# A change to a kernel

A Trainium2 kernel in Tile. Each change is traced through the code before it is run; then its result is given, and at the end why.

## The inputs

From the reference program:

~~~python
D_MODEL = 1024
BATCH = 1
SEQ = 1024
DEPTH = 1
PLE_DIM = 256
NORM_EPS = 1e-6
S5_WIDTH = 512
S5_GROUP = 16
S5_GROUPS = S5_WIDTH // S5_GROUP
S5_STATE = 64
S5_DT_MIN = 1e-3
S5_DT_MAX = 1e-1
LRU_WIDTH = 1280
LRU_HEADS = 10
LRU_HEAD_DIM = LRU_WIDTH // LRU_HEADS
LRU_C = 8.0
CONV_WIDTH = 4
IN_SPLITS = (
    S5_WIDTH,
    2 * S5_WIDTH,
    2 * S5_WIDTH + LRU_WIDTH,
    2 * S5_WIDTH + 2 * LRU_WIDTH,
    2 * S5_WIDTH + 2 * LRU_WIDTH + D_MODEL,
)
IN_COLS = 2 * S5_WIDTH + 2 * LRU_WIDTH + 2 * D_MODEL
kernel_name = 'hybrid_s5_rglru_gated_parallel'
~~~

The reference program's inputs, by name, type and shape:

~~~text
x: float32 [1, 1024, 1024]
p: float32 [1, 1, 1024, 256]
g_pre: float32 [1, 1024]
w_in: float32 [1, 1024, 5632]
s5_a_re: float32 [1, 32, 64]
s5_a_im: float32 [1, 32, 64]
s5_log_dt: float32 [1, 32]
s5_b_re: float32 [1, 32, 64, 16]
s5_b_im: float32 [1, 32, 64, 16]
s5_c_re: float32 [1, 32, 16, 64]
s5_c_im: float32 [1, 32, 16, 64]
s5_d: float32 [1, 512]
w_glu: float32 [1, 512, 1024]
w_bs: float32 [1, 512, 1024]
conv_w: float32 [1, 4, 1280]
conv_b: float32 [1, 1280]
lru_w_a: float32 [1, 10, 128, 128]
lru_b_a: float32 [1, 1280]
lru_w_x: float32 [1, 10, 128, 128]
lru_b_x: float32 [1, 1280]
lru_lambda: float32 [1, 1280]
w_bl: float32 [1, 1280, 1024]
w_out: float32 [1, 1024, 1024]
g_post: float32 [1, 1024]
w_ple: float32 [1, 256, 1024]
w_ple_gate: float32 [1, 1024, 1024]
~~~

## The kernel

This version passes the check below. Parts that the changes do not touch are left out, as marked.

~~~python
import math
from contextlib import ExitStack
import concourse.bass as bass
import concourse.tile as tile
from concourse import mybir
from concourse._compat import with_exitstack
from concourse.masks import make_identity
F32 = mybir.dt.float32
F32R = mybir.dt.float32r
I32 = mybir.dt.int32
AF = mybir.ActivationFunctionType
ALU = mybir.AluOpType
PSUM = bass.MemoryType.PSUM
DRAM = bass.MemoryType.DRAM
P = 128
NT = 1024
HT = 512
ND = 8
NS = 4
NL = 10
# ... lines 21 to 29 left out
def weight_plan():
    blocks, quads = [], []
    def chunk(names):
        first = len(blocks)
        blocks.extend(names)
        return (first, len(names))
    def cut(c):
        for o in range(0, c[1], 4):
            quads.append(("plain", c, o, min(4, c[1] - o)))
    def col(name, m, ks):
        return [(name, k, m) for k in ks]
    def plain(names):
        for o in range(0, len(names), 8):
            cut(chunk(names[o:o + 8]))
    for m in range(0, ND, 2):
        plain(col("w_ple", m, range(2)) + col("w_ple", m + 1, range(2)))
    lo, hi = range(4), range(4, ND)
    plain(col("w_in", 0, lo) + col("w_in", 1, lo))
    plain(col("w_in", 2, lo) + col("w_in", 0, hi))
    plain(col("w_in", 1, hi) + col("w_in", 2, hi))
    plain(col("w_in", 3, range(ND)))
    for m in (*range(36, 44), *range(28, 36), 4, 5):
        plain(col("w_in", m, range(ND)))
    def gated(m, head):
        c = chunk(col("w_in", m, range(ND)))
        quads.append(("plain", c, 0, 4))
        if head >= 0:
            plain([("w_a", head, 0), ("w_x", head, 0)])
        quads.append(("plain", c, 4, 4))
    for m in range(NL):
        gated(8 + m, m - 1)
# ... lines 61 to 76 stand in the diff
        cut(chunk(col("w_out", m, ks) + col("w_out", m + 2, ks)))
    for m, ks in ((0, lo), (4, lo), (0, hi)):
        outs(m, ks)
    for m in range(0, ND, 2):
        c0, c1 = (chunk(col("w_out", m + i, range(ND))) for i in range(2))
        quads.extend((part, c0, c1, 4) for part in ("O2", "S3", "S1", "O4" if m else "S4"))
    for m, ks in ((1, hi), (5, hi), (4, hi)):
        outs(m, ks)
    cs = [chunk(col("w_ple_gate", m, range(ND))) for m in range(ND)]
    for h in range(2):
        if not h:
            for ks in (lo, hi):
                cut(chunk(col("w_ple_gate", 0, ks) + col("w_ple_gate", 1, ks)))
        for c in cs[0 if h else 2:]:
            cut(c)
    return blocks, quads
BLOCKS, QUADS = weight_plan()
FIRST = ("O2",)
def chunk_users():
    last, begun = {}, {}
    for i, q in enumerate(QUADS):
        for c in q[1:2] if q[0] == "plain" else q[1:3]:
            if q[0] in FIRST or q[0] == "plain" and q[2] == 0:
# ... lines 100 to 103 left out
class Weights:
# ... lines 105 to 107 left out
    def __init__(self, ctx, tc, src):
        self.nc = tc.nc
        self.src = src
        self.rawp = ctx.enter_context(tc.tile_pool(name="wraw", bufs=self.RAW))
        self.tmp = ctx.enter_context(tc.tile_pool(name="wtmp", bufs=1))
        self.ring = ctx.enter_context(tc.tile_pool(name="wring", bufs=self.RING))
# ... lines 114 to 122 left out
    def load(self, c):
        if c[1] == 2:
            t = self.tmp.tile([P, 2 * P], F32, tag="rawg", name=f"wraw{self.loads}")
# ... lines 126 to 128 left out
        self.nc.sync.dma_start(t[:, :c[1] * P], self.src[:, c[0] * P:(c[0] + c[1]) * P])
        return t
    def fetch(self, upto):
        while self.fetched <= min(upto, len(QUADS) - 1):
            q = QUADS[self.fetched]
            need = 2 if q[0] in FIRST else 1 if q[0] == "plain" and q[2] == 0 else 0
# ... lines 135 to 138 left out
            for c in q[1:1 + need]:
                live.append(LAST[self.fetched, c])
                self.raws[c] = self.load(c)
            self.fetched += 1
    def sum(self, upto):
        G = self.nc.gpsimd
        while len(self.ready) <= min(upto, len(QUADS) - 1):
# ... lines 146 to 149 left out
            if q[0] == "O2" and len(self.done) < i:
                return
            def add(name, a, b, op, into=None):
                if into is None:
                    s[name] = self.tmp.tile([P, HT], F32, tag=name, name=f"w{name}_{i}")
# ... lines 155 to 157 left out
            if q[0] == "plain":
                _, c, o, n = q
                self.ready.append((self.raws[c][:, o * P:(o + n) * P], n))
                continue
            if q[0] in FIRST:
                r0, r1 = (self.raws[c] for c in q[1:3])
                s.update(A11=r0[:, :HT], A12=r0[:, HT:], A21=r1[:, :HT], A22=r1[:, HT:])
            if q[0] == "O2":
                self.lows(i)
                add("S1", "A21", "A22", ALU.add)
                add("S2", "S1", "A11", ALU.subtract)
            if q[0] in ("S4", "O4"):
                add("S4", "A12", "S2", ALU.subtract, "S2")
            if q[0] == "S3":
                add("S3", "A11", "A21", ALU.subtract, "A21")
            self.ready.append((s[q[0].replace("O", "S")], 4))
    def make(self, upto):
        nc = self.nc
        while len(self.done) <= min(upto, len(QUADS) - 1):
            i = len(self.done)
            self.sum(i)
            src, n = self.ready[i]
            t = self.ring.tile([P, 2, 4, P], F32R, tag="q", name=f"wq{i}")
            hi = t[:, 0].rearrange("p b m -> p (b m)")[:, :n * P]
            lo = t[:, 1].rearrange("p b m -> p (b m)")[:, :n * P]
            nc.scalar.activation(hi, src, AF.Copy)
            q = QUADS[i]
            if q[0] == "plain" and BLOCKS[q[1][0]][0] in self.BY_DMA:
                nc.scalar.activation(lo, src, AF.Copy, scale=-1.0)
                nc.gpsimd.dma_start(lo.bitcast(F32), src, accum_op=ALU.add)
            else:
                self.owed.append((i, lo, src, hi))
            self.done.append(t)
    def lows(self, upto):
        while self.owed and self.owed[0][0] <= upto:
            _, lo, src, hi = self.owed.pop(0)
            self.nc.vector.tensor_tensor(lo, src, hi.bitcast(F32), ALU.subtract)
    def next(self):
        self.make(self.pos)
        self.lows(self.pos)
        t = self.done[self.pos]
        n = QUADS[self.pos][3]
        self.pos += 1
        return [(t[:, 0, b, :], t[:, 1, b, :]) for b in range(n)]
    def ahead(self, held=1):
        n = self.pos + self.RING - 1 - held
        self.make(n)
        self.lows(n - 1)
        self.fetch(n + 8)
        self.sum(n + 2)
@with_exitstack
def tile_hybrid_trunk(
    ctx: ExitStack,
    tc: tile.TileContext,
    x: bass.AP,
    p: bass.AP,
    w: bass.AP,
    cpar: bass.AP,
    spar: bass.AP,
    out: bass.AP,
):
    nc = tc.nc
    V, S, G, T = nc.vector, nc.scalar, nc.gpsimd, nc.tensor
    const = ctx.enter_context(tc.tile_pool(name="const", bufs=1))
    dram = ctx.enter_context(tc.tile_pool(name="dram", bufs=1, space=DRAM))
    px = ctx.enter_context(tc.tile_pool(name="px", bufs=2, space=PSUM))
    wide_ctx = ExitStack()
    pw2 = wide_ctx.enter_context(tc.tile_pool(name="pw2", bufs=3, space=PSUM))
    W = Weights(ctx, tc, w)
    pages = ctx.enter_context(tc.tile_pool(name="pages", bufs=1))
    page_pool = {i: pages for i in range(14)}
    def page(i, name, dt=F32R):
        return page_pool[i].tile([P, 2 * NT], dt, tag=f"pg{i}", name=name)
    ple_d = dram.tile([ND, P, NT], F32, name="ple_d")
    sgl_d = dram.tile([ND, P, NT], F32, name="sgl_d")
# ... lines 233 to 239 stand in the diff
        t = const.tile(shape, dt, name=name)
        if value is not None:
            V.memset(t, value)
        return t
    ones = cst([P, P], "ones", 1.0)
    ident = cst([P, P], "ident")
    make_identity(nc, ident)
    halfpi = cst([P, 1], "halfpi", math.pi / 2)
    cp_t = cst([P, sum(n for _, n in CPAR)], "cp_t")
    sp8 = cst([P, NL], "sp8")
    nsp8 = cst([P, NL], "nsp8")
    cp = {}
    o = 0
    for nm, n in CPAR:
        cp[nm] = cp_t[:, o:o + n]
        o += n
    gpre, gpost, conv_w, conv_b, b_a, b_x = (
        cp[n] for n in ("g_pre", "g_post", "conv_w", "conv_b", "b_a", "b_x"))
    HALF = [slice(0, HT), slice(HT, NT)]
    def split(hi, lo, src, eng=None):
        S.activation(hi, src, AF.Copy)
        (eng or V).tensor_tensor(lo, src, hi.bitcast(F32), ALU.subtract)
    def three(ps, wb, xb, start, stop, more=False):
        (wh, wl), (xh, xl) = wb, xb
        T.matmul(ps, wh, xh, start=start, stop=False, skip_group_check=more)
        T.matmul(ps, wh, xl, start=False, stop=False, skip_group_check=more)
# ... lines 266 to 272 stand in the diff
        for g in list(bg):
            if next(g, bg) is bg:
                bg.remove(g)
    def drain():
        while bg:
            tick()
    def plain(nk, rhs, name, halves=(0, 1), wblocks=None):
        ps = {h: bank(f"ps_{name}_{h}") for h in halves}
        k = 0
        while k < nk:
            if wblocks is None:
                W.ahead()
            for wb in (wblocks or W.next()):
                for h in halves:
                    three(ps[h], wb, rhs(k, h), k == 0, k == nk - 1)
                k += 1
            if wblocks is None:
                tick()
        return ps
    def two(nk, rhs, name, pre=lambda k: None, ps=None):
        if ps is None:
            ps = [[bank(f"ps_{name}{t}_{h}") for h in range(2)] for t in range(2)]
        for k0 in range(0, nk, 4):
            wb = W.next()
            if k0 + 4 <= nk:
                wb += W.next()
            n = len(wb) // 2
            for k in range(k0, k0 + n):
                pre(k)
                if k % 2 == 0:
                    W.ahead(2)
                for t in range(2):
                    for h in range(2):
                        three(ps[t][h], wb[t * n + k - k0], rhs(k, h), k == 0, k == nk - 1)
                tick()
        return ps
    def rows(rhs, name, nk=ND, between=lambda q: False):
        ps = wide(f"ps_{name}")
        k, held = 0, 1
        while k < nk:
            W.ahead(held)
            for wb in W.next():
                for h in range(2):
                    three(ps[:, HALF[h]], wb, rhs(k, h), k == 0, k == nk - 1)
                k += 1
                if k % 2 == 0:
                    tick()
            held = 1 + bool(between(k // 4 - 1))
        return ps
    def tok_rstd(v, ssqs, n, name, res, diag):
        nch = n // P
        ps = px.tile([P, HT], F32, tag="px", name=f"pst_{name}")
        for c in range(nch):
            for j, ssq in enumerate(ssqs):
# ... lines 327 to 330 left out
        V.tensor_scalar(var, ps[:, :nch], 1.0 / (ND * P), EPS, ALU.mult, ALU.add)
        S.activation(sd, var, AF.Sqrt)
# ... lines 333 to 341 left out
        for h in range(n // HT):
            pb = px.tile([P, HT], F32, tag="px", name=f"psb_{name}_{h}")
            for c in range(4):
                T.matmul(pb[:, c * P:(c + 1) * P], ones, diag[:, 4 * h + c, :], start=True, stop=True)
            res.append(pb)
        yield
    def pexp(take, src, n):
        x0, kf, q, e, m1 = (take(n) for _ in range(5))
        si = take(n).bitcast(I32)
        V.tensor_scalar(x0, src, -87.3, 89.0, ALU.max, ALU.min)
# ... lines 352 to 354 left out
        V.tensor_scalar(kf, kf, MAGIC, None, ALU.subtract)
# ... lines 356 to 370 left out
        V.tensor_scalar(q, sc, 0.5, None, ALU.subtract)
# ... lines 372 to 378 left out
    def weave(*gens):
        gens = list(gens)
        while gens:
            for g in list(gens):
                if next(g, weave) is weave:
                    gens.remove(g)
            yield
    def quarter(t):
        return t.rearrange("p (k n) -> p k n", n=HT)
    tc.swap_default_side()
    s5x = ExitStack()
    sk = s5x.enter_context(tc.tile_pool(name="sk", bufs=1))
    pctx = ExitStack()
    prob = pctx.enter_context(tc.tile_pool(name="prob", bufs=1))
    pro = pctx.enter_context(tc.tile_pool(name="pro", bufs=1))
    x_half = [pool.tile([P, 4, NT], F32, name=f"xt{i}") for i, pool in enumerate((pro, prob))]
    def xt(k, s=slice(0, NT)):
        return x_half[k // 4][:, k % 4, s]
    def two_rows(i, name, dt=F32):
        return page(i, name, dt).rearrange("p (k n) -> p k n", k=2)
# ... lines 399 to 403 left out
    scratch = page(8, "scratch", F32)
# ... lines 405 to 407 left out
    braw = page(7, "braw", F32)
    ET = mybir.EngineType
    ctx.enter_context(tc.manual_schedule(engines={ET.PE, ET.DVE, ET.Activation, ET.Pool}))
# ... lines 411 to 422 left out
    warm = px.tile([P, HT], F32, tag="px", name="warm")
    for _ in range(10):
        T.matmul(warm[:, :P], ones, ones, start=True, stop=True)
    def load_x(ks):
        for k in ks:
            nc.sync.dma_start(xt(k), x[k * P:(k + 1) * P, :])
    W.fetch(0)
    for k in range(2):
        for h in range(2):
            nc.sync.dma_start(pf[:, k, HALF[h]], p[k * P:(k + 1) * P, HALF[h]])
    load_x(range(0, 3))
    W.fetch(1)
    load_x(range(3, 6))
    W.fetch(2)
    load_x(range(6, 8))
    nc.sync.dma_start(cp_t, cpar)
    W.fetch(3)
    nc.sync.dma_start(pt, spar[:, :NPT])
    W.fetch(4)
    def weights(upto):
        W.make(upto)
        W.lows(upto)
    S.activation(nsp8[:, 0:1], halfpi, AF.Sqrt)
    weights(0)
    for k in range(2):
        for h in range(2):
            split(p_hi[:, k, HALF[h]], p_lo[:, k, HALF[h]], pf[:, k, HALF[h]])
# ... lines 450 to 453 left out
    def s5_params():
        used = [NPT]
        def take(n):
            used[0] += n
            assert used[0] <= 2 * NT
# ... lines 459 to 513 left out
        V.tensor_scalar(kq, kq, MAGIC, None, ALU.subtract)
# ... lines 515 to 517 left out
        S.activation(sn, ph, AF.Sin, scale=0.5)
        S.activation(cs, ph, AF.Sin, scale=-0.5, bias=halfpi)
# ... lines 520 to 562 left out
        def wide(t, sign):
            if sign:
                s_ = take(32)
                G.tensor_tensor(s_, t, sgn.to_broadcast([P, 32]), ALU.mult)
                t = s_
            return t.unsqueeze(2).to_broadcast([P, 32, 16])
# ... lines 569 to 600 left out
    def hplain(k, h):
        hi, lo = hq[f"B{1 + k // 4}{1 + h}"]
        return hi[:, k % 4, :], lo[:, k % 4, :]
    def h_hi(k):
        for h in range(2):
            xs = xt(k, HALF[h])
            V.scalar_tensor_tensor(xs, xs, gpre[:, k:k + 1], rb[h], ALU.mult, ALU.mult)
            S.activation(hplain(k, h)[0], xs, AF.Copy)
    def h_lo(k):
        for h in range(2):
            hi, lo = hplain(k, h)
# ... lines 612 to 616 left out
    def evict(m):
        sb = ple_sb[m // 2][:, m % 2]
        S.activation(sb, rows_ps[m], AF.Copy)
# ... lines 620 to 629 left out
    for m in range(ND):
        if m % 2 == 0:
            wb = W.next()
        ps = wide(f"ps_ple{m}")
        rows_ps.append(ps)
        for k in range(2):
            for h in range(2):
                three(ps[:, HALF[h]], wb[2 * (m % 2) + k], (p_hi[:, k, HALF[h]], p_lo[:, k, HALF[h]]), k == 0, k == 1)
            if k == 0 and m == 7:
                next(stats)
        if m == 5:
            next(stats)
            next(stats)
# ... lines 643 to 648 left out
        W.fetch(9)
    h_pages((("B11", 0), ("B12", 10)))
# ... lines 651 to 656 left out
    S.activation(d_skip, pt[:16, NPT - 32:], AF.Copy)
    def u_half(m, h, ps, up):
        up = up.rearrange("p (j k) -> p j k", j=8)
        S.activation(up.rearrange("p j k -> p k j"), ps.rearrange("p (k j) -> p k j", j=8), AF.Copy)
        nc.sync.dma_start(u_d[m].rearrange("g c j k -> (g c) j k")[:, :, 64 * h:64 * h + 64], up)
    ups = quarter(page(9, "ups", F32))
    us = [wide(f"ps_u{t}") for t in range(3)]
    wbs = [W.next() for _ in range(3)]
    def u_col(t, k, wb):
        for h in range(2):
            three(us[t][:, HALF[h]], wb[k % 4], hplain(k, h), k == 0, k == ND - 1)
    for k in range(4):
        if k == 2:
            h_pages((("B21", 4), ("B22", 12)))
        if k:
            h_hi(k + 1)
            h_lo(k)
            W.make(6 + k)
            W.lows(5 + k)
# ... lines 676 to 680 left out
    W.lows(9)
    h_lo(7)
    bg.append(prep_all(7))
    for t in range(3):
        wb = W.next()
        for k in range(4, ND):
            u_col(t, k, wb)
            if k % 2:
                W.ahead()
                tick()
        for h in range(2):
            up = ups[:, 2 * t + h, :] if t < 2 else pro.tile([P, HT], F32, tag=f"up{h}", name=f"up{h}")
            u_half(t, h, us[t][:, HALF[h]], up)
    pctx.close()
    ev = s5x.enter_context(tc.tile_pool(name="ev", bufs=2))
    wk = s5x.enter_context(tc.tile_pool(name="wk", bufs=1))
# ... lines 697 to 702 left out
    def s5_table(hb):
        i0 = 2 * hb
        tt = wk.tile([P, 2, 2, P], F32, tag="tt", name=f"tt{hb}", bufs=2)
# ... lines 706 to 709 left out
        for m in range(7):
# ... lines 711 to 713 left out
            src = tt[:, :, :, 0:n]
            dst = tt[:, :, :, n:2 * n]
            V.tensor_tensor(dst, src, er, ALU.mult)
            V.tensor_tensor(sb[:, :, :, :n], src, ei, ALU.mult)
            V.tensor_tensor(dst[:, 0], dst[:, 0], sb[:, 1, :, :n], ALU.subtract)
# ... lines 719 to 723 left out
    def s5_out_weights(hb):
        if hb == 0:
            G.tensor_tensor(cc[:, 0], cc[:, 0], sgn.to_broadcast([P, 512]), ALU.mult)
        ca = wk.tile([P, 4, 9, 16], F32, tag="ca", name=f"ca{hb}", bufs=2)
# ... lines 728 to 730 left out
        c1, c2 = (t[:, 4 * hb:4 * hb + 4, :].unsqueeze(2).to_broadcast([P, 4, 9, 16]) for t in (c_1, c_2))
        G.tensor_tensor(ca, pr, c1, ALU.mult)
        G.tensor_tensor(t9, pi, c2, ALU.mult)
        G.tensor_tensor(ca, ca, t9, ALU.subtract)
    def s5_main(hb, table, before):
        b, i0, g0 = hb // 2, 2 * hb, 4 * (hb % 2)
# ... lines 737 to 746 left out
        V.tensor_tensor(wt, wt, wu, ALU.subtract)
# ... lines 748 to 758 left out
        nc.sync.dma_start(U, u_d[b][g0:g0 + 4].rearrange("g c j k -> (c j) g k"))
        ps = px.tile([P, HT], F32, tag="px", name=f"pwin{hb}")
# ... lines 761 to 763 left out
        S.activation(win.rearrange("p g n -> p (g n)"), ps, AF.Copy)
        yield
        kt = wk.tile([P, 576], F32, tag="kt", name=f"kt{hb}")[:16, :HT].rearrange("p (g m) -> p g m", g=4)
        ps = px.tile([P, HT], F32, tag="px", name=f"pkt{hb}")
# ... lines 768 to 770 left out
        S.activation(kt.rearrange("p g m -> p (g m)"), ps[:16, :], AF.Copy)
# ... lines 772 to 778 left out
        next(table, None)
        yield
        pq = wk.tile([P, 4, P], F32, tag="win", name=f"pq{hb}").rearrange("p (r i) n -> p r i n", r=2)
        for g2 in range(2):
            for r in range(2):
                S.activation(pq[64 * g2:64 * g2 + 64, r], pin[64 * r:64 * r + 64, :, g2, :], AF.Copy)
# ... lines 785 to 790 left out
        V.tensor_tensor(q[:, 1], ta[:, 1], tb[:, 0], ALU.subtract)
# ... lines 792 to 797 left out
        next(table, None)
# ... lines 799 to 803 left out
        for g2 in range(2):
            s = slice(64 * g2, 64 * g2 + 64)
            V.tensor_tensor(q[:64, :, g2, 1:], ta[s, 0, :, :e], tb[s, 1, :, :e], ALU.subtract)
            V.tensor_tensor(q[64:, :, g2, 1:], ta[s, 1, :, :e], tb[s, 0, :, :e], ALU.add)
        next(table, None)
        yield
        def finish():
# ... lines 811 to 813 left out
            ps = px.tile([P, HT], F32, tag="px", name=f"py{hb}")
# ... lines 815 to 819 left out
            S.activation(ysb.rearrange("p g k -> p (g k)"), ps, AF.Gelu_apprx_tanh)
            nc.sync.dma_start(y_d[b][:, :, g0:g0 + 4].rearrange("j c g k -> (j c) g k"), ysb)
# ... lines 822 to 829 left out
        before = lambda: None
# ... lines 831 to 834 left out
    def light(wm, dst, silu, tile, **kw):
        ps = rows(hplain, f"L{wm}", **kw)
        t = tile(f"sg_{wm}")
        S.activation(t, ps, AF.Sigmoid)
        if silu:
            V.tensor_tensor(t, t, ps, ALU.mult)
        nc.sync.dma_start(dst, t)
    def ev_tile(name):
        return ev.tile([P, NT], F32, tag="c", name=name)
    u3 = rows(hplain, "u3")
    def u_last():
        up = ev_tile("up3")
        for h in range(2):
            u_half(3, h, u3[:, HALF[h]], up[:, HALF[h]])
        yield
    bg.append(u_last())
    bg.append(s5_all())
    for m in range(ND):
        light(36 + m, sgl_d[m], False, ev_tile)
    for m in range(ND):
        light(28 + m, sgs_d[m], False, ev_tile)
    for m in range(2):
        light(4 + m, sil_d[m], True, ev_tile)
    drain()
# ... lines 859 to 870 stand in the diff
        g = l1.tile([P, NT], F32, tag="g", name=f"g{m}", bufs=2)
        r, i, ta, sq = (l1.tile([P, NT], F32, tag=n, name=f"{n}{m}") for n in ("r", "i", "ta", "sq"))
        chl = l1.tile([P, 2, NT], F32R, tag="chl", name=f"chl{m}")
        def conv(ps):
            S.activation(c, ps, AF.Identity, scale=w_[3], bias=conv_b[:, m:m + 1])
            for d in (1, 2, 3):
                V.scalar_tensor_tensor(c[:, d:], ps[:, :NT - d], w_[3 - d], c[:, d:], ALU.mult, ALU.add)
        def early():
            yield
            for h in range(2):
                split(chl[:, 0, HALF[h]], chl[:, 1, HALF[h]], c[:, HALF[h]])
        def gate(ps):
            S.activation(sq, ps, AF.Sigmoid)
            V.tensor_tensor(g, sq, ps, ALU.mult)
        held = []
        def gates(h):
            if h == 0:
                held.extend(W.next())
            for t, b, bias in ((r, held[0], b_a), (i, held[1], b_x)):
                ps = px.tile([P, HT], F32, tag="px", name=f"pg{m}{h}")
                three(ps, b, (chl[:, 0, HALF[h]], chl[:, 1, HALF[h]]), True, True)
                S.activation(t[:, HALF[h]], ps, AF.Sigmoid, bias=bias[:, m:m + 1])
            if h == 1:
                bg.append(late())
            return h == 0
        def late():
            S.activation(ta, r, AF.Tanh, scale=sp8[:, m:m + 1])
            V.tensor_tensor(i, i, c, ALU.mult)
            S.activation(r, r, AF.Exp, scale=nsp8[:, m:m + 1])
            S.activation(sq, r, AF.Square)
            yield
            V.scalar_tensor_tensor(ta, sq, 1.0, ta, ALU.add, ALU.mult)
            S.activation(ta, ta, AF.Sqrt)
            yield
# ... lines 905 to 920 stand in the diff
        conv, early, gate, gates = lru_head(m)
        conv(rows(hplain, f"rx{m}", between=between))
        bg.append(early())
        gate(rows(hplain, f"rg{m}"))
        between = gates
# ... lines 926 to 948 stand in the diff
    geo = []
    def gel_build():
        for _ in range(5):
            yield
        for b in range(NS):
            t = page(12 + b, f"geo{b}").rearrange("p (s n) -> p s n", s=2)
            geo.append(t)
            S.activation(t[:, 0], gel[b // 2][:, b % 2], AF.Copy)
# ... lines 957 to 1013 stand in the diff
    mgt = []
    def mgrow(d):
        return mgt[d // 2][:, d % 2]
    def mg(q, k):
# ... lines 1018 to 1024 stand in the diff
        else:
            S.activation(hi, src, AF.Copy)
        late.append((eng or V, lo, src, hi))
        flush(1)
    def flush(n=0):
        while len(late) > n:
            eng, lo, src, hi = late.pop(0)
            eng.tensor_tensor(lo, src, hi.bitcast(F32), ALU.subtract)
    def op_split(name, k, src, copy=False):
# ... lines 1034 to 1049 stand in the diff
        yield
        yield
        k = d % 4
        if d < 4:
            op_split("B11", k, mg(11, k))
            flush()
            return
        op_split("B21", k, mg(21, k))
        q11, q12, q22, t = mg(11, k), mg(12, k), mg(22, k), tmp[:, k % 2, :]
        V.tensor_tensor(q11, q12, q11, ALU.subtract)
        V.tensor_tensor(t, q22, q11, ALU.subtract)
        op_split("T2", k, t)
        yield
        V.tensor_tensor(q12, q22, q12, ALU.subtract)
        op_split("T3", k, q12)
        V.tensor_tensor(mg(21, k), mg(21, k), t, ALU.subtract)
        flush()
    def ysr_(k, h):
        return ys[k][:, 0, HALF[h]], ys[k][:, 1, HALF[h]]
    for _ in range(3):
# ... lines 1070 to 1081 stand in the diff
    def t1_ops():
        op("T1", 16)
        for k in range(4):
            if k == 3:
                yield
                yield
            op_split("T1", k, mg(11, k), k % 2 == 1)
            if k:
                flush()
                yield
    def b22_ops():
        op("B22", 7)
        for k in range(4):
            op_split("B22", k, mg(22, k), k % 2 == 1)
            if k % 2:
                flush()
                yield
    def last_op():
        op("T4", 12)
        for k in range(4):
            op_split("T4", k, mg(21, k))
            if k % 2:
# ... lines 1104 to 1110 stand in the diff
    sq, ssq = ([t[:, HALF[i]] for i in range(2)] for t in (
        h2.tile([P, NT], F32, tag=f"g{j}", name=n) for j, n in enumerate(("sq", "ssq"))))
# ... lines 1113 to 1119 stand in the diff
        counts[h] += 1
        if n == 0:
            S.activation(ssq[h], src, AF.Square)
        else:
            add_square(h)
            S.activation(sq[n % 2], src, AF.Square)
            pending[h].append(sq[n % 2])
    def add_square(h):
        for t in pending[h]:
            V.tensor_tensor(ssq[h], ssq[h], t, ALU.add)
        pending[h].clear()
    def product(ps, name, start):
        W.ahead()
        hi, lo = mop[name]
        for k, wb in enumerate(W.next()):
            three(ps, wb, (hi[:, k, :], lo[:, k, :]), start and k == 0, k == 3, not start)
        tick()
    bg.append(t1_ops())
    xs = [bank(f"oX{p}") for p in range(4)]
    for p_ in range(4):
        product(xs[p_], "B11", True)
        S.activation(mixt(2 * p_, 1), xs[p_], AF.Copy)
        if p_ > 1:
            S.activation(mixt(2 * p_, 0), xs[p_], AF.Copy)
    bg.append(b22_ops())
    for p_ in range(2):
        product(xs[p_], "B21", False)
        S.activation(mixt(2 * p_, 0), xs[p_], AF.Copy)
        square(0, xs[p_])
    add_square(0)
    for p_ in range(4):
        u, c21, c22 = mixt(2 * p_, 1), mixt(2 * p_ + 1, 0), mixt(2 * p_ + 1, 1)
        ps = bank(f"oY{p_}")
        product(ps, "T2", True)
        V.tensor_tensor(u, u, ps, ALU.add)
        if p_ == 3:
            bg.append(last_op())
        ps = bank(f"oZ{p_}")
        product(ps, "T3", True)
        V.tensor_tensor(c21, u, ps, ALU.add)
        ps = bank(f"oW{p_}")
        product(ps, "T1", True)
# ... lines 1162 to 1164 left out
        ps = bank(f"oV{p_}")
        product(ps, "B22", True)
        V.tensor_tensor(u, u, ps, ALU.add)
        square(1, u)
    drain()
    x1hl = {}
    squares = [[], []]
    def post_half(h):
        out_ = []
        while squares[h]:
# ... lines 1175 to 1177 left out
        st = tok_rstd(dg[:, 2, 32 * h:32 * h + 32], [ssq[h]], HT, f"post{h}", out_, dg[:, h, :])
        if h == 0:
            yield
        next(st)
        next(st)
# ... lines 1183 to 1186 left out
        x1hl[h] = hl = quads8(mpg[h], f"x1hl{h}")
        for k in range(ND):
            mk = mixt(k, h)
            V.tensor_tensor(mk, mk, rb, ALU.mult)
            V.scalar_tensor_tensor(x1(k, h), mk, gpost[:, k:k + 1], x1(k, h), ALU.mult, ALU.add)
            lagged(hl(1, k), x1(k, h), hl(0, k), G if k in (1, 3, 4, 5) else V)
            if k == ND - 1:
                flush()
            yield
    def gate_half(h, hl):
        def rhs(k, _):
            return hl(0, k), hl(1, k)
        first = {}
        if h:
            for n in range(4):
                q, m = n // 2, n % 2
                if not q:
                    first[m] = bank(f"ps_pg{h}{m}")
                W.ahead()
                for b, wb in enumerate(W.next()):
                    three(first[m], wb, rhs(4 * q + b, h), q + b == 0, q * b == 3)
                tick()
        for m in range(ND):
            pl = plp[:, m % 4, :]
            nc.sync.dma_start(pl, ple_d[m][:, HALF[h]])
            sb = sbp[:, m % 4, :]
            def finish(ps, cs):
                S.activation(sb[:, cs], ps, AF.Sigmoid)
                V.tensor_tensor(sb[:, cs], sb[:, cs], pl[:, cs], ALU.mult)
                V.tensor_tensor(sb[:, cs], sb[:, cs], x1(m, h)[:, cs], ALU.add)
                nc.sync.dma_start(out[m * P:(m + 1) * P, h * HT + cs.start:h * HT + cs.stop], sb[:, cs])
            if h or m < ND - 1:
                finish(first.get(m) or plain(ND, rhs, f"pg{h}{m}", (h,))[h], slice(0, HT))
                continue
            W.ahead()
            wq = [W.next(), W.next()]
            for c in range(2):
                cs = slice(c * HT // 2, (c + 1) * HT // 2)
                ps = bank(f"ps_pgz{c}")[:, :HT // 2]
# ... lines 1226 to 1239 stand in the diff
    drain()
    gate_half(0, x1hl[0])
def kernel(**inputs):
    import numpy as np
    import concourse.bacc as bacc
    from concourse.bass_utils import run_bass_kernel_spmd
    a = {n: np.asarray(v) for n, v in inputs.items()}
    def cols(v):
        return v.reshape(-1, P).T
    blocks = []
    for nm, k, m in BLOCKS:
        if nm in ("w_a", "w_x"):
            blocks.append(a["lru_" + nm][0, k])
        else:
            blocks.append(a[nm][0, k * P:(k + 1) * P, m * P:(m + 1) * P])
    def states(v):
        return np.concatenate([np.tile(v.T, (2, 1)), v.reshape(16, P).T], axis=1)
    def stacked(re, im):
        def rows(t):
            return t.transpose(1, 0, 2).reshape(64, 512)
        return np.concatenate([np.concatenate([rows(t) for t in (re, im)]),
                               np.concatenate([rows(t) for t in (im, re)])], axis=1)
    v = {
# ... lines 1263 to 1268 left out
        "conv_w": a["conv_w"][0].reshape(4, NL, P).transpose(2, 1, 0).reshape(P, NL * 4),
# ... lines 1270 to 1285 left out
    aps = [
        nc.dram_tensor(n, t.shape, mybir.dt.from_np(t.dtype), kind="ExternalInput").ap()
        for n, t in arrays.items()
    ]
    aps.append(nc.dram_tensor("out_t", (NT, NT), F32, kind="ExternalOutput").ap())
# ... lines 1291 to 1294 left out
~~~

## The check

Each version is built for the chip and then run in the instruction-level simulator with its race detector on. The run must end, and the outputs must be finite and agree with the reference within bounds. A version can fail by a data race, a semaphore race, a deadlock, NaN or inf, wrong values, a read of memory that it has not written, or a refusal by the build. The simulator fills memory that was never written with NaN and refuses most reads of bytes that still belong to an earlier tile. Tile gives a tile its slot at its first write; tiles of one tag take their slots in the order in which the code first writes them, while other ready work may be reordered; a deadlock over slots is found when the kernel is built. The race detector takes semaphore waits and drains, with what follows from them, as order. Queue order serves between TensorE's matmuls and transposes, except in the row-tile case below; on another engine it does not order a compute instruction's write after an earlier compute instruction's read, whatever the distance. It also counts as data races, when nothing orders them, two engines on one PSUM bank and 32-partition quadrant, reads included; two matmuls from different row tiles of one tiling mode into one bank and quadrant; and two Pool instructions in which different Q7 cores both read or both write the same 16 partitions, the cores being counted from each operand's start partition. A wait on an engine's compute instruction covers its earlier compute instructions. Most reads of SBUF or PSUM bytes last written under another tensor's name are refused, padding included.

## Change 1, to the kernel above

~~~diff
--- before.py
+++ after.py
@@ -61,16 +61,20 @@
         plain(col("w_in", 18 + m, range(ND)))
     gated(6, NL - 1)
     plain(col("w_in", 7, range(ND)))
-    for d in range(ND):
-        if d == 3:
-            for j in range(NS):
-                plain(col("w_glu", 4 + j, range(NS)) + col("w_glu", j, range(NS)))
-        if d == 0:
-            for ks in (range(0, 4), range(4, 8), range(8, 10)):
-                plain(col("w_bl", 0, ks) + col("w_bl", 1, ks))
-        elif d > 1:
-            for ks in (range(0, 8), range(8, 10)):
-                plain(col("w_bl", d, ks))
+    hi2 = range(8, NL)
+    for ks in (lo, hi):
+        for m in (0, 4):
+            plain(col("w_bl", m, ks) + col("w_bl", m + 2, ks))
+    plain([b for m in range(0, ND, 2) for b in col("w_bl", m, hi2)])
+    for j in range(NS):
+        plain(col("w_glu", 4 + j, range(NS)) + col("w_glu", j, range(NS)))
+    for m in range(0, ND, 2):
+        c0, c1 = (chunk(col("w_bl", m + i, range(8))) for i in range(2))
+        for part in ("O2", "S1", "P", "S3", "S4", "A22"):
+            if part == "P":
+                plain(col("w_bl", m, hi2) + col("w_bl", m + 1, hi2))
+            else:
+                quads.append((part, c0, c1, 4))
     for n in range(0, ND, 2):
         plain([b for d in F_ROWS[n:n + 2] for b in col("w_bs", d, range(NS))])
     def outs(m, ks):
@@ -233,7 +237,6 @@
     sgs_d = dram.tile([ND, P, NT], F32, name="sgs_d")
     sil_d = dram.tile([NS, P, NT], F32, name="sil_d")
     ms_d = dram.tile([ND, P, NT], F32, name="ms_d")
-    yl_d = dram.tile([P, NT], F32, name="yl_d")
     u_d = dram.tile([NS, 8, 16, 8, P], F32, name="u_d")
     y_d = dram.tile([NS, 8, 16, 8, P], F32, name="y_d")
     def cst(shape, name, value=None, dt=F32):
@@ -266,7 +269,9 @@
         T.matmul(ps, wl, xh, start=False, stop=stop, skip_group_check=more)
     def bank(name):
         return pp.tile([P, HT], F32, tag="pp", name=name)
+    wides = [0]
     def wide(name):
+        wides[0] += 1
         return pw2.tile([P, NT], F32, tag="pw2", name=name)
     bg = []
     def tick():
@@ -859,12 +864,21 @@
     s5x.close()
     lctx = ExitStack()
     l1 = lctx.enter_context(tc.tile_pool(name="l1", bufs=1))
-    yl_home = {m: i for m, i in enumerate((2, 3, 6, 7, 8, 9, 4, 5, 10, 11))}
     yl, yl_raw = {}, {}
-    def yl_page(m):
-        t = page(yl_home[m], f"yl{m}", F32).rearrange("p (s n) -> p s n", s=2)
-        yl[m] = t.bitcast(F32R)
-        return t
+    yr = []
+    def yrow(k):
+        if k % 2 == 0:
+            yr.append(page(6 + k // 2, f"yr{k // 2}", F32).rearrange("p (k n) -> p k n", k=2))
+        return yr[k // 2][:, k % 2]
+    bops = {}
+    def bop(name, i, j):
+        bops[name] = [quarter(page(n, f"b{name}{n}")) for n in (i, j)]
+    bop("B11", 2, 3)
+    def bq(q, k):
+        return yr[(k + 4 * (q // 20)) // 2][:, k % 2, HALF[q % 10 - 1]]
+    def bsplit(name, k, src):
+        hi, lo = bops[name]
+        split(hi[:, k, :], lo[:, k, :], src)
     def lru_head(m):
         w_ = [conv_w[:, 4 * m + j:4 * m + j + 1] for j in range(4)]
         c = l1.tile([P, NT], F32, tag="c", name=f"c{m}", bufs=2)
@@ -905,16 +919,16 @@
             V.tensor_tensor(i, i, ta, ALU.mult)
             V.tensor_tensor_scan(sq, r, i, 0.0, ALU.mult, ALU.add)
             yield
-            t = l1.tile([P, NT], F32, tag=f"yr{m}", name=f"yr{m}") if m in (6, 7) else g
+            t = yrow(m) if m < 8 else l1.tile([P, NT], F32, tag=f"yr{m}", name=f"yr{m}")
             V.tensor_tensor(t, sq, g, ALU.mult)
             yl_raw[m] = t
-            if m == NL - 1:
-                nc.sync.dma_start(yl_d, t)
-            if m < 6:
-                yl_page(m)
-                S.activation(yl[m][:, 0], t, AF.Copy)
+            yield
+            if m < 4:
+                bsplit("B11", m, bq(11, m))
                 yield
-                V.tensor_tensor(yl[m][:, 1], t, yl[m][:, 0].bitcast(F32), ALU.subtract)
+                V.tensor_tensor(bq(11, m), bq(12, m), bq(11, m), ALU.subtract)
+            elif m < 8:
+                V.tensor_tensor(bq(12, m - 4), bq(22, m - 4), bq(12, m - 4), ALU.subtract)
         return conv, early, gate, gates
     between = lambda q: False
     for m in range(NL):
@@ -926,23 +940,26 @@
     gel = []
     def gel_load():
         for i in range(2):
-            gel.append(page(i, f"gel{i}", F32).rearrange("p (b n) -> p b n", b=2))
+            gel.append(page(10 + i, f"gel{i}", F32).rearrange("p (b n) -> p b n", b=2))
         for b in range(NS):
             v = gel[b // 2][:, b % 2].rearrange("p (j k) -> p j k", j=8)
             for g in range(8):
                 nc.sync.dma_start(v[16 * g:16 * g + 16], y_d[b][:, :, g].rearrange("j c k -> c j k"))
+    while wides[0] % 3 != 1:
+        wide("skip")
     light(6, sil_d[2], True, lambda name: l1.tile([P, NT], F32, tag="c", name=name, bufs=2), between=between)
     light(7, sil_d[3], True, lambda name: l1.tile([P, 2, NT], F32R, tag="chl", name=name).bitcast(F32)[:, 0])
     drain()
     gel_load()
-    for m in range(6, NL):
-        t = yl_page(m)
-        if m % 2:
-            V.tensor_copy(yl[m][:, 0], yl_raw[m])
-        else:
-            S.activation(yl[m][:, 0], yl_raw[m], AF.Copy)
-        V.tensor_tensor(yl[m][:, 1], yl_raw[m], t[:, 0], ALU.subtract)
+    bop("B21", 0, 1)
+    for k in range(4):
+        bsplit("B21", k, bq(21, k))
+    for m in (8, 9):
+        yl[m] = page(m - 4, f"yl{m}").rearrange("p (s n) -> p s n", s=2)
+        split(yl[m][:, 0], yl[m][:, 1], yl_raw[m])
     lctx.close()
+    wide_ctx.close()
+    pp = ctx.enter_context(tc.tile_pool(name="pp", bufs=6, space=PSUM))
     rp = ctx.enter_context(tc.tile_pool(name="rp", bufs=1))
     page_pool.update({i: rp for i in (14, 15, 16, 17, 18)})
     h2 = ctx.enter_context(tc.tile_pool(name="h2", bufs=1))
@@ -957,57 +974,140 @@
             yield
             V.tensor_tensor(t[:, 1], gel[b // 2][:, b % 2], t[:, 0].bitcast(F32), ALU.subtract)
             yield
-    def ylr(k, h):
-        return yl[k][:, 0, HALF[h]], yl[k][:, 1, HALF[h]]
-    def bl(ds):
-        gs = {}
-        for d in ds:
-            gs[d] = h2.tile([P, NT], F32, tag=f"g{d % 2}", name=f"blg{d}")
-            nc.sync.dma_start(gs[d], sgl_d[d])
-        if len(ds) > 1:
-            ps = [wide(f"ps_bl{d}") for d in ds]
-            two(NL, ylr, "bl", ps=[[t[:, HALF[h]] for h in range(2)] for t in ps])
-        else:
-            ps = [rows(ylr, f"bl{ds[0]}", nk=NL)]
-        for t, d in zip(ps, ds):
-            V.tensor_tensor(gs[d], gs[d], t, ALU.mult)
-            nc.sync.dma_start(ms_d[d], gs[d])
+    def bprod(ps, name, start):
+        W.ahead()
+        hi, lo = bops[name]
+        for k, wb in enumerate(W.next()):
+            three(ps, wb, (hi[:, k, :], lo[:, k, :]), start and k == 0, k == 3, not start)
+        tick()
+    def btail(ps, wb, h, start):
+        for k, w_ in zip((8, 9), wb):
+            three(ps, w_, (yl[k][:, 0, HALF[h]], yl[k][:, 1, HALF[h]]), start and k == 8, k == 9, not start)
+    def brow(d, h, gt, ps):
+        V.tensor_tensor(gt, gt, ps, ALU.mult)
+        nc.sync.dma_start(ms_d[d][:, HALF[h]], gt)
     bg.append(gel_build())
-    bl((0, 1))
-    bl((2,))
+    bu = quarter(page(18, "bu", F32))
+    xs = [bank(f"bX{p}") for p in range(4)]
+    gts = []
+    for p_ in range(4):
+        bprod(xs[p_], "B11", True)
+        S.activation(bu[:, p_, :], xs[p_], AF.Copy)
+        if p_ < 2:
+            gts.append(h2.tile([P, NT], F32, tag=f"g{p_}", name=f"bg{p_}"))
+            for i in range(2):
+                nc.sync.dma_start(gts[p_][:, HALF[i]], sgl_d[4 * p_ + 2 * i][:, HALF[0]])
+    for p_ in range(4):
+        bprod(xs[p_], "B21", False)
+    for q in range(2):
+        W.ahead()
+        wb = W.next()
+        for i in range(2):
+            btail(xs[2 * q + i], wb[2 * i:2 * i + 2], 0, False)
+            brow(4 * q + 2 * i, 0, gts[q][:, HALF[i]], xs[2 * q + i])
+        tick()
     drain()
-    ysf = [page(i, f"ysf{i}", F32).rearrange("p (k n) -> p k n", k=2) for i in range(2)]
+    bop("T2", 16, 17)
+    bop("T1", 2, 3)
+    def t_ops():
+        for k in range(4):
+            t = btmp[:, k % 2, :]
+            V.tensor_tensor(t, bq(22, k), bq(11, k), ALU.subtract)
+            bsplit("T2", k, t)
+            yield
+            V.tensor_tensor(bq(21, k), bq(21, k), t, ALU.subtract)
+            yield
+        for k in range(4):
+            bsplit("T1", k, bq(11, k))
+            yield
+    ysf = [page(10 + i, f"ysf{i}", F32).rearrange("p (k n) -> p k n", k=2) for i in range(2)]
     def ysr(j):
         return ysf[j // 2][:, j % 2]
     for j in range(NS):
         nc.sync.dma_start(ysr(j), sil_d[j])
-    et = page(11, "et", F32).rearrange("p (i n) -> p i n", i=2)
+    et = page(0, "et", F32).rearrange("p (i n) -> p i n", i=2)
+    btmp = quarter(page(1, "btmp", F32))
+    bg.append(t_ops())
     def ger(k, h):
         return geo[k][:, 0, HALF[h]], geo[k][:, 1, HALF[h]]
-    def by_slot(t):
-        return t.rearrange("p (k j) -> p j k", j=8)
-    ys = []
+    def brows(rhs, name, nk):
+        ps = [bank(f"ps_{name}{h}") for h in range(2)]
+        for k in range(nk):
+            if k % 4 == 0:
+                W.ahead()
+                wb = W.next()
+            for h in range(2):
+                three(ps[h], wb[k % 4], rhs(k, h), k == 0, k == nk - 1)
+            if k % 2:
+                tick()
+        return ps
+    def by_slot(t, h):
+        return t.rearrange("p (k j) -> p j k", j=8)[:, 4 * h:4 * h + 4]
+    def slots(ps):
+        return ps.rearrange("p (j k) -> p j k", j=4)
     for j in range(NS):
         t, y = et[:, j % 2], ysr(j)
-        pb = rows(ger, f"eb{j}", nk=NS)
-        S.activation(by_slot(t), pb.rearrange("p (j k) -> p j k", j=8), AF.Sigmoid)
+        for h, ps in enumerate(brows(ger, f"eb{j}", NS)):
+            S.activation(by_slot(t, h), slots(ps), AF.Sigmoid)
         V.tensor_tensor(t, t, y, ALU.mult)
-        pa = rows(ger, f"ea{j}", nk=NS)
-        V.tensor_tensor(by_slot(y), by_slot(t), pa.rearrange("p (j k) -> p j k", j=8), ALU.mult)
-        ys.append(page((16, 17, 18, 0)[j], f"ys{j}").rearrange("p (s n) -> p s n", s=2))
-        S.activation(ys[j][:, 0], y, AF.Copy)
-        V.tensor_tensor(ys[j][:, 1], y, ys[j][:, 0].bitcast(F32), ALU.subtract)
-    def yl_last():
-        t = yl_page(NL - 1)
-        nc.sync.dma_start(t[:, 1], yl_d)
-        yield
-        V.tensor_copy(yl[NL - 1][:, 0], t[:, 1])
-        V.tensor_tensor(yl[NL - 1][:, 1], t[:, 1], t[:, 0], ALU.subtract)
-    bg.append(yl_last())
-    for d in range(3, ND):
-        bl((d,))
+        for h, ps in enumerate(brows(ger, f"ea{j}", NS)):
+            V.tensor_tensor(by_slot(y, h), by_slot(t, h), slots(ps), ALU.mult)
     drain()
-    mpg = ((7, 8, 12, 13), (14, 15, 16, 17))
+    ys = []
+    def late_ops():
+        for name, i, j, q in (("T3", 12, 13, 12), ("B22", 14, 15, 22), ("T4", 0, 1, 21)):
+            bop(name, i, j)
+            for k in range(4):
+                bsplit(name, k, bq(q, k))
+                if k % 2:
+                    yield
+        yield
+        for j in range(NS):
+            ys.append(page(PG[(16, 17, 18, 0)[j]], f"ys{j}").rearrange("p (s n) -> p s n", s=2))
+            for h in range(2):
+                split(ys[j][:, 0, HALF[h]], ys[j][:, 1, HALF[h]], ysr(j)[:, HALF[h]])
+                yield
+    PG = (9, 18, 5, 2, 3, 16, 17, 10, 11, 12, 13, 4, 14, 15, 0, 1, 6, 7, 8)
+    late_bl = late_ops()
+    next(late_bl)
+    bg.append(late_bl)
+    for p_ in range(4):
+        m, u = 2 * p_, bu[:, p_, :]
+        ga = h2.tile([P, NT], F32, tag="g0", name=f"ga{p_}")
+        gb = h2.tile([P, NT], F32, tag="g1", name=f"gb{p_}")
+        nc.sync.dma_start(ga, sgl_d[m + 1])
+        nc.sync.dma_start(gb[:, :HT], sgl_d[m][:, HALF[1]])
+        z, w_, v = (bank(f"b{n}{p_}") for n in "ZWV")
+        bprod(z, "T2", True)
+        V.tensor_tensor(z, z, u, ALU.add)
+        S.activation(u, z, AF.Copy)
+        bprod(w_, "T1", True)
+        S.activation(gb[:, HT:], w_, AF.Copy)
+        V.tensor_tensor(w_, w_, u, ALU.add)
+        W.ahead()
+        wb = W.next()
+        btail(v, wb[2:], 1, True)
+        W.ahead(2)
+        hi, lo = bops["T3"]
+        for k, b in enumerate(W.next()):
+            three(z, b, (hi[:, k, :], lo[:, k, :]), False, k == 3, True)
+        tick()
+        S.activation(u, z, AF.Copy)
+        V.tensor_tensor(v, v, gb[:, HT:], ALU.add)
+        V.tensor_tensor(v, v, u, ALU.add)
+        brow(m + 1, 1, ga[:, HALF[1]], v)
+        btail(w_, wb[:2], 1, False)
+        W.ahead(2)
+        hi, lo = bops["B22"]
+        for k, b in enumerate(W.next()):
+            three(w_, b, (hi[:, k, :], lo[:, k, :]), False, k == 3, True)
+        tick()
+        brow(m, 1, gb[:, :HT], w_)
+        btail(z, wb[2:], 0, False)
+        bprod(z, "T4", False)
+        brow(m + 1, 0, ga[:, HALF[0]], z)
+    drain()
+    mpg = ((10, 11, 14, 15), (0, 1, 6, 7))
     def quads8(idx, name):
         t = [[quarter(page(idx[2 * s + q], f"{name}{s}{q}")) for q in range(2)] for s in range(2)]
         return lambda s, k: t[s][k // 4][:, k % 4, :]
@@ -1018,7 +1118,7 @@
         return mgrow(k + 4 * (q // 20))[:, HALF[q % 10 - 1]]
     mop = {}
     def op(name, i):
-        mop[name] = [quarter(page(i + s, f"m{name}{s}")) for s in range(2)]
+        mop[name] = [quarter(page(PG[i + s], f"m{name}{s}")) for s in range(2)]
     def lagged(lo, src, hi, eng=None, copy=False):
         if copy:
             V.tensor_copy(hi, src)
@@ -1034,16 +1134,16 @@
         lagged(mop[name][1][:, k, :], src, mop[name][0][:, k, :], V, copy)
     op("B11", 7)
     op("B21", 9)
-    mgt = [page(3 + i, f"mg{i}", F32).rearrange("p (k n) -> p k n", k=2) for i in range(4)]
+    mgt = [page(PG[3 + i], f"mg{i}", F32).rearrange("p (k n) -> p k n", k=2) for i in range(4)]
     op("T2", 12)
     op("T3", 14)
-    tmp = quarter(page(1, "mtmp", F32))
-    gsp = page(11, "gsp", F32).rearrange("p (k n) -> p k n", k=2)
+    tmp = quarter(page(PG[1], "mtmp", F32))
+    gsp = page(PG[11], "gsp", F32).rearrange("p (k n) -> p k n", k=2)
     late, gls = [], []
     def sgs_load():
         n = len(gls)
         if n < ND:
-            g = gsp[:, n // 2 % 2] if n % 2 else h2.tile([P, NT], F32, tag=f"g{n // 2 % 2}", name=f"gs{n}")
+            g = h2.tile([P, NT], F32, tag=f"g{n // 2 % 2}", name=f"gs{n}") if n % 2 else gsp[:, n // 2 % 2]
             nc.sync.dma_start(g, sgs_d[F_ROWS[n]])
             gls.append(g)
     def merged(d):
@@ -1070,12 +1170,10 @@
         sgs_load()
     for n, d in enumerate(F_ROWS):
         sgs_load()
-        ps = rows(ysr_, f"F{d}", nk=NS)
-        V.tensor_tensor(mgrow(d), gls[n], ps, ALU.mult)
+        for h, ps in enumerate(brows(ysr_, f"F{d}", NS)):
+            V.tensor_tensor(mgrow(d)[:, HALF[h]], gls[n][:, HALF[h]], ps, ALU.mult)
         G.dma_start(mgrow(d), ms_d[d], accum_op=ALU.add)
         bg.append(merged(d))
-    wide_ctx.close()
-    pp = ctx.enter_context(tc.tile_pool(name="pp", bufs=6, space=PSUM))
     x1p = []
     def x1(k, h):
         return x1p[k // 2][:, k % 2, HALF[h]]
@@ -1104,7 +1202,7 @@
                 yield
         flush()
         for i in (3, 4, 5, 6):
-            x1p.append(page(i, f"x1{i}", F32).rearrange("p (k n) -> p k n", k=2))
+            x1p.append(page(PG[i], f"x1{i}", F32).rearrange("p (k n) -> p k n", k=2))
         for k in range(ND):
             nc.sync.dma_start(x1p[k // 2][:, k % 2], x[k * P:(k + 1) * P, :])
     mix = {1: [None] * 2, 0: [None] * 2}
@@ -1113,7 +1211,7 @@
     counts, pending = [0, 0], [[], []]
     def mixt(row, h):
         if mix[h][row // 4] is None:
-            mix[h][row // 4] = quarter(page(((0, 2), (18, 11))[h][row // 4], f"mix{h}{row // 4}", F32))
+            mix[h][row // 4] = quarter(page(PG[((0, 2), (18, 11))[h][row // 4]], f"mix{h}{row // 4}", F32))
         return mix[h][row // 4][:, row % 4, :]
     def square(h, src):
         n = counts[h]
@@ -1226,14 +1324,14 @@
                 for k in range(ND):
                     three(ps, wq[k // 4][k % 4], [v[:, cs] for v in rhs(k, h)], k == 0, k == ND - 1)
                 finish(ps, cs)
-    dg = quarter(page(1, "diags", F32))
+    dg = quarter(page(PG[1], "diags", F32))
     bg.append(post_half(1))
     for name, row in (("T4", 1), ("T4", 3), ("T4", 5), ("T4", 7), ("B21", 4), ("B21", 6)):
         c, ps = mixt(row, 0), bank(f"oV{row}")
         product(ps, name, True)
         V.tensor_tensor(c, c, ps, ALU.add)
         squares[0].append(c)
-    plp, sbp = (quarter(page(i, n, F32)) for i, n in ((9, "plp"), (10, "sbp")))
+    plp, sbp = (quarter(page(PG[i], n, F32)) for i, n in ((9, "plp"), (10, "sbp")))
     drain()
     bg.append(post_half(0))
     gate_half(1, x1hl[1])
~~~

### Trace

1. The hunks, in order.
   - Weight plan: `w_bl` becomes eight lo/hi quads, two tail quads, eight `w_glu` quads, then per row pair "O2","S1",plain,"S3","S4","A22".
   - `yl_d` goes, and `wides` counts `wide()` calls.
   - `lru_head`: `yrow` (pages 6..9), `bop("B11", 2, 3)`, T1 and T3 formed in place; `yr8` and `yr9` move into tags of `l1`.
   - After the heads: `gel` to pages 10, 11; skipped `wide` tiles; B21 on pages 0, 1; `yl8` and `yl9` on pages 4, 5; `wide_ctx` closed early and `pp` (6 banks) opened there.
   - `bl` is replaced by `bprod`, `btail`, `brow`, `t_ops`, `brows`, `late_ops` and a loop over four row pairs.
   - The later phases go through the `PG` permutation. `sgs_load` swaps its parity, and F uses two banks per row.

2. Weight order. The kernel takes B11 ×4 (m = 0,2,4,6, lo), B21 ×4 (hi), two tail quads, eight glu quads, then six quads per pair. The plan emits the same: `for m in (0, 4): plain(m, m + 2)` gives 0,2,4,6 for lo, then for hi. Tail quad q holds m = 4q and 4q+2, which matches `wb[2 * i:2 * i + 2]` into `xs[2 * q + i]`. "A22" resolves to `s["A22"]`, which S1 and S3 leave alone. Lines 146-149, which set up `s`, are left out. The order agrees.

3. Algebra. For m < 4 row 11 becomes B12−B11 = T1, and for m = 4..7 row 12 becomes B22−B12 = T3. `t_ops` gives T2 = B22−T1 and turns 21 into B21−T2. In the pair loop z = S2·T2 + P1, and w = S1·T1 + z. v = tail + S1·T1 + z + S3·T3. w adds S4·B22 and its tail; z adds S3·T3, A22·T4 and its tail. These are three of the four Winograd outputs with the sign of T4 turned, and the fourth (row m, half 0) is formed in `xs` before the loop, so the arithmetic holds.

4. Does accumulation survive `V.tensor_tensor(z, z, u, ALU.add)`? The Trainium skill's PSUM page says VectorE writes leave the has_written bits alone, and a matmul without the first flag adds where the bit is set. `bprod(z, "T2", True)` set every column of this one-bank tile, and no other group's start touches that bank. The V add has one PSUM input, so it is also legal.

5. PSUM room. `px` has 2 banks and `pw2` had 3×2. It closes before `pp` takes 6, and no later printed line calls `wide` or `rows`. Calls to `wide` before the skip: 8+3+1+18+20 = 50, so two "skip" tiles are made to reach 52. They are never written, so by first-write allocation they take no slot. Nothing reads them either.

6. Held weights. Let the P quad be i. `W.ahead(2)` at pos i+1 makes up to pos+RING−3, recycling up to i−2; at pos i+2 it recycles up to i−1. P is read last in `btail(z, wb[2:], 0, False)`, before the `W.ahead()` inside `bprod(z, "T4", False)`. P is still live for every read.

7. Page handovers. T1 takes 2, 3 after the last B11 read; `ysf` takes 10, 11 after `drain()` finishes `gel_build`; `et` and `btmp` take 0, 1 after the B21 products; T3 and B22 take 12..15 after glu has read `geo`. `t_ops` has 12 yields against 16 ticks in eight `brows`, then a drain. For `brows`, `by_slot(t, h)` is [P,4,128] and `slots(ps)` is [P,4,128]. All of these hold.

8. Are the operands of the pair loop emitted before the products read them? `late_ops` yields after k=1 and k=3 of each name. `tick()` advances each generator once, and `drain()` beforehand left `bg` empty. Trip p_=0:
   - `next(late_bl)`: T3 k=0,1.
   - `bprod(z, "T2", True)` reads T2, then ticks: T3 k=2,3.
   - `bprod(w_, "T1", True)` reads T1, then ticks: B22 k=0,1.
   - The tail `btail(v, wb[2:], 1, True)` has no tick.
   - The T3 loop reads T3 k=0..3, all emitted; its tick: B22 k=2,3.
   - The B22 loop reads B22 k=0..3, all emitted; its tick: `bop("T4", 0, 1)`, T4 k=0,1.
   - `btail(z, wb[2:], 0, False)` has no tick.
   - `bprod(z, "T4", False)` runs `for k, wb in enumerate(W.next())` over k=0..3, and its `tick()` stands after the loop.

9. So the T4 product of pair 0 reads `hi[:, 2, :]`, `hi[:, 3, :]` and the same parts of `lo`, while `bsplit("T4", 2, ...)` and `bsplit("T4", 3, ...)` come only at the tick after it. Can another advance slip in? `W.ahead` calls `make`, `lows`, `fetch` and `sum`, none of which touches `bg` in the printed lines. `brow` issues one multiply and one DMA. The five advances before the product are: the bare `next`, T2, T1, T3, B22. Six are needed.

10. What do those bytes hold? The T4 tiles are new tiles of tags pg0 and pg1. The first 4 KiB per partition of each is written by k=0,1. The remaining 4 KiB still carries `et`'s second row on page 0. On page 1 `btmp` only ever wrote k%2 = 0,1, so k=2,3 there were last written by the older `B21` lo operand. A dependency cannot be drawn to a writer that comes later in code; the later writes merely wait for the reads. There is therefore no cycle, and the read meets another tile's bytes, which the simulator refuses. For p_ ≥ 1 T4 is complete.

11. Remaining places, briefly. `PG` maps 7,8 → 10,11 and 9,10 → 12,13 for merged B11 and B21; 3..6 → 2,3,16,17; 12,13 → 14,15; 14,15 → 0,1; and tmp 1 → 18. The old tiles there are finished after the last `drain()`. `ys` sits on PG[16,17,18,0] = 6,7,8,9 and is written in the last steps of `late_ops`, after the splits of `bq`. Nothing there is met earlier than step 9.

12. Weighing. The T4 gap depends only on the order of emission, so it occurs on every schedule. It comes before any output comparison. No race or slot cycle was found ahead of it. The forecast is a refused read of bytes that the T4 tiles have not written, in the first row pair.

Verdict before the run: it reads memory that it has not written, or goes out of bounds (chance of passing: 4 in 100).

### Result

The version read memory that it had not written, or went out of bounds.

~~~text
RuntimeError: Attempt to read data for sbuf tensor bT40_5248 (id: 491) accessed memory that's potentially conflicting with
  - et_4839 (line 234, id: 461)
~~~

## Trying a fix

Steps 8 to 10 found this fault: `bT40_5248` is the T4 hi tile on page 0, and `et_4839` owns its unwritten half. The product needs six advances and has five. A second `next(late_bl)` before the loop supplies it without displacing a product or weight.

~~~diff
--- before.py
+++ after.py
@@ -1071,4 +1071,5 @@
     late_bl = late_ops()
     next(late_bl)
+    next(late_bl)
     bg.append(late_bl)
     for p_ in range(4):
~~~

The T2, T1, T3 and B22 ticks now emit B22 k=0,1, B22 k=2,3, T4 k=0,1 and T4 k=2,3, so T4 is whole before its product. The earlier T3 splits use pages 12 and 13, already free after `drain()`. The `ys` splits move up one tick but still follow every `bq` read. No tile is added. The remaining risk is a second fault in the phases never reached, where the `PG` handovers appear sound. Chance of passing: 82 in 100.

The patched version passed the check.

The run confirms that one more advance before the loop makes T4 whole for its first reader, and that no second fault stood behind it under this check; the patched version was not run on a chip. The patch cures the fault and adds no wait to the T4 product beyond the one on its own operand. Every step of `late_ops` that a tick emits now comes one advance earlier: the T3 splits of k=2,3, for one, are emitted ahead of the first T2 product instead of behind it. The printed code shows no other place to mend.

## Why change 1 failed

The deciding rule is that a tile's reader must come, in the order of emission, after the writes of all the bytes it reads. It comes from the check, which refuses most reads of bytes that still belong to an earlier tile. Before the change no T4 operand of `w_bl` existed: `bl` read `yl` tiles that were split before their readers.

By the code a chip would be harmed too (not run): the matmuls would take old `et` and B21 bytes for half of T4, and in the first pair the row `m + 1`, half 0, would be wrong.

The trace in hindsight. The forecast was right, and by the true cause. Steps 8 and 9 decided it, and step 10 named the tile whose bytes were met. The counts of 50 `wide` calls, two skips, 12 yields and 16 ticks also hold when recounted. Step 2 rested partly on left-out lines that set up `s`, and step 5 on no left-out line calling `wide`. The patched version keeps all that steps 2 to 7 examined and passed, so those doubts are settled for the simulator; no second fault showed.

To carry over. When a background generator advanced by ticks prepares an operand, count its advances up to the first product that reads it, on the first trip, and note whether the tick stands before or after that product's reads. A later trip or a final drain does not help the first reader.
